# A change to a kernel

A Trainium2 kernel in raw Bass. Each change is traced through the code before it is run; then its result is given, and at the end why.

## The inputs

From the reference program:

~~~python
D_MODEL = 1024
BATCH = 1
SEQ = 512
DEPTH = 2
D_MLSTM = D_MODEL
N_MLSTM_HEADS = 4
MLSTM_HEAD_DIM = D_MLSTM // N_MLSTM_HEADS
D_CONV = D_MODEL
N_CONV_GROUPS = 8
D_MIX = D_MLSTM + D_CONV
D_IN_PROJ = 2 * D_MLSTM + 2 * D_CONV
MLSTM_CONV_K = 4
CONFORMER_CONV_K = 31
CHUNK = 128
D_FF = 4 * D_MODEL
N_ADA = 6
EPS = 1e-6
DEPTH_2 = 1
GRID_W = 64
CTX_LEN = 256
CONV_W = 1024
CONV_K = 3
N_HEADS = 16
HEAD_DIM = 64
ATTN_W = N_HEADS * HEAD_DIM
WIN_ROWS_MAX = 8
WIN_COLS = 16
ROPE_BASE = 10000.0
N_BRANCH = 2
IN_SIZES = [CONV_W] * 4 + [ATTN_W] * 4 + [D_MODEL] * N_BRANCH
IN_COLS = sum(IN_SIZES)
K_OFF = 4 * CONV_W + ATTN_W
V_END = 4 * CONV_W + 3 * ATTN_W
_drawn_inputs = setup_inputs
def setup_inputs(seed=0):
    out = dict(first_inputs(seed))
    for name, value in second_inputs(seed + 1).items():
        if name != "x":
            out[name + "_2"] = value
    return out
def setup_inputs(seed=0):
    import zlib
    import numpy as np
    out = dict(_drawn_inputs(seed))
    spreads = {}
    factors = {'b_conv_m': 4.333,
     'g_mh': 3.238,
     'b_dw': 3.922,
     'b_cn': 7.292,
     'conv_b_2': 8.0,
     'rpb_2': 8.0}
    for name, (base, spread) in spreads.items():
        noise = np.random.default_rng([zlib.crc32(name.encode()), seed]).standard_normal(out[name].shape)
        drawn = base * np.exp(spread * noise) if base else spread * noise
        out[name] = __import__('jax').numpy.asarray(drawn.astype(out[name].dtype))
    for name, factor in factors.items():
        out[name] = (out[name] * factor).astype(out[name].dtype)
    return out
~~~

## The kernel

This version passes the check below. Parts that the changes do not touch are left out, as marked.

~~~python
from collections import deque
from contextlib import ExitStack
import numpy as np
import concourse.bass as bass
from concourse import mybir
F32 = mybir.dt.float32
BF16 = mybir.dt.bfloat16
F32R = mybir.dt.float32r
ALU = mybir.AluOpType
ACT = mybir.ActivationFunctionType
AX = mybir.AxisListType
P = 128
# ... lines 13 to 15 left out
DEPTH = 2
HEADS, HEAD_D = 4, 256
CONV_M, CONV_G = 4, 31
# ... lines 19 to 23 left out
ROWS = T // GRID
# ... lines 25 to 27 left out
CH_COLS = P // ROWS
N_CH = T // P
K_COLS = 32
K_START = [0, 8, 24, 32]
TOEP = 48
RPB_W = 64
# ... lines 34 to 36 left out
RAW, HL, PIECE = 4, 2, 1024
# ... lines 38 to 53 left out
    def mark(self, *key):
        self.count += self.step
        assert self.place.setdefault(key, self.count) == self.count, key
        return self.sem
    def at(self, *key):
        return self.sem, self.place.get(key, 0)
# ... lines 60 to 64 left out
    def wait_ge(self, sem, value):
        if isinstance(self.e, Dry):
            return
        assert value > 0, sem.name
        if self.seen.get(sem.name, 0) < value:
            self.seen[sem.name] = value
            self.engine.wait_ge(sem, value)
# ... lines 72 to 77 stand in the diff
def weight_plan(A):
    plan = []
    def gemm_blocks(key, w, row0, kt, col0, groups, between=(), first=0):
        between = deque(between)
        for g in range(groups):
            for kh in range(kt // 4):
                row = row0 + 512 * ((kh + first) % (kt // 4))
                plan.append(block((key, g, kh), w[row:row + 512, col0 + g * 512:col0 + g * 512 + 512], True))
                if between:
                    plan.append(between.popleft())
        plan.extend(between)
        plan[:] = [b for b in plan if b]
    def gemv_blocks(key, w, g0, g1):
# ... lines 91 to 97 stand in the diff
        for pair in range(4):
            for kh in range(2):
                plan.append(two_ranges((f"glu{l}{pair}", 0, kh),
                                       [w_in[512 * kh:512 * kh + 512, col + 256 * pair:col + 256 * pair + 256]
                                        for col in (GLU_B, GLU_A)]))
                plan.extend(some(1, rest))
        for half in range(2):
            gemm_blocks(f"x_m{l}{half}", w_in, 0, DT, X_M + 512 * half, 1, some(2, rest))
            gemm_blocks(f"z{l}{half}", w_in, 0, DT, Z + 512 * half, 1, some(2, rest))
            for h in (2 * half, 2 * half + 1):
                wq, wk, wv = (A[w][l, h].rearrange("(k p) n -> p k n", p=P) for w in ("w_q", "w_k", "w_v"))
# ... lines 109 to 117 stand in the diff
            q = int(step[-1])
            if step[:2] == "up":
                gemm_blocks(f"{step}_{l}", A["w_ff1"][l], 0, DT, q * 1024, 2, some(4, follow))
            else:
                gemm_blocks(f"{step}_{l}", A["w_ff2"][l], q * 1024, DT, 0, 2, some(4, follow))
    w2 = A["w_in_2"][0]
    for key, col in (("q2", 4096), ("k2", 5120), ("v2", 6144), ("g_b", 9216), ("z_b", 7168)):
        gemm_blocks(key, w2, 0, DT, col, 2)
    gemm_blocks("w_out_attn", A["w_out_attn_2"][0], 0, DT, 0, 2)
    for half in range(2):
        for key, col in (("z_a", 3072), ("b_gate", 0), ("c_gate", 1024), ("x_in", 2048)):
# ... lines 129 to 175 left out
def build(nc, A, out):
    ctx = ExitStack()
    with ctx:
        signals = []
        def signal(name, step=1):
            signals.append(Signal(ctx.enter_context(nc.semaphore(name)), step))
            return signals[-1]
        base = (nc.sbuf_base + 63) // 64 * 64
        n_arena = (nc.sbuf_usable_end - base) // 32 * 32
        ctx.enter_context(nc.sbuf_tensor("arena", [P, n_arena // 4 - 16], F32))
        def at(name, slot, shape, dtype=F32, part=0):
            return nc.alloc_sbuf_tensor_at(name, shape, dtype, offset=base + int(slot * SLOT) + 4 * part)
# ... lines 188 to 190 left out
        raw = [at(f"w_raw{i}", 2 * i, [P, PIECE]) for i in range(RAW)]
# ... lines 192 to 201 left out
        ones = at("ones", 103, [P, P], part=128)
# ... lines 203 to 214 left out
        mod2, mod2c = column(24), column(16)
        s_mix, s_mlp, g_mixo, g_mlpo = ([column(8) for _ in range(DEPTH)] for _ in range(4))
        s_2, s_2c, g_2o = column(8), column(8), column(8)
        cact = column(56)
        stage = at("param_rows", 90, [P, 9, P])
        x_tok = at("x_tok", 80, [P, N_CH, D])
        gemv_row = [at(f"gemv_row{i}", 101 + i, [P, T]) for i in range(2)]
# ... lines 222 to 299 left out
        w_landed = [signal(f"w_landed{i}", 16) for i in range(RAW)]
        first_landed = {blk: signal("w_first_landed{}{}".format(*blk), 16) for blk in w_first}
        first_done = signal("w_first_products")
        raw_free = [ctx.enter_context(nc.semaphore(f"raw_free{i}")) for i in range(RAW)]
        full = signal("bank_full")
        consts, rot_ready = signal("constants"), signal("rotation_ready")
        params_ready, cact_ready = signal("params_ready"), signal("cact_ready")
# ... lines 307 to 312 stand in the diff
        h_tmp, h_hi_ready, h_ready = signal("h_scaled"), signal("h_hi_ready"), signal("h_ready")
        glu_gate, conv_in, pad_ready = signal("glu_gate"), signal("conv_in"), signal("pad_ready")
        tap, tap_product, pool_tap = signal("vector_tap"), signal("tap_product"), signal("pool_tap")
        xm_hi_ready, xm_f, xm_lo_ready = signal("xm_hi_ready"), signal("xm_f"), signal("xm_lo_ready")
        conv4_first = signal("conv4_first_tap")
# ... lines 318 to 353 left out
        plan = weight_plan(A)
        piece_no, n_pieces, slot_of, n_split = {}, 0, {}, 0
        for key, pieces, is_split in plan:
# ... lines 357 to 361 left out
        split_keys = [key for key, _, is_split in plan if is_split]
        split_by_vector = [(key, 0, 1) for key in (*(f"up0_{l}" for l in range(DEPTH)), "glu10", "q2")]
        read_by = {}
        class Banks:
            def __init__(self):
                self.free, self.open, self.ends, self.of, self.before = list(range(8)), {}, [None] * 8, {}, {}
            def take(self, key, drained):
                i = self.free.pop(0)
                if self.ends[i] is not None:
                    before, which = self.ends[i]
# ... lines 372 to 379 stand in the diff
                self.ends[i] = drained
                self.free.append(i)
            def release(self, key):
                self.free.append(self.open.pop(key))
            def close(self, key):
                self.release(key)
                return full.mark(*key)
        class Feed:
            def __init__(self, make):
                self.make, self.next, self.ready, self.pieces = make, 0, set(), 0
            def step(self):
                key, pieces, is_split = plan[self.next]
# ... lines 392 to 423 left out
        class Gemv:
            targets = {"ada0": [(mod[0], 48)], "ada1": [(mod[1], 48)], "mod2": [(mod2, 24), (mod2c, 16)]}
            def __init__(self):
                self.waiting = []
            def goals(self, name, g):
                return [dst for dst, n in self.targets[name] if 4 * g < n]
            def drained(self, name, g):
                return mod_ready, (name, len(self.goals(name, g)) - 1, g)
            def take(self):
                while self.waiting:
                    yield self.waiting.pop(0)
        class Taps:
            def __init__(self, taps, do):
                self.taps, self.do, self.n, self.limit = taps, do, 0, 0
            def run(self, n):
                for _ in range(min(n, self.limit - self.n)):
                    self.do(*self.taps[self.n])
                    self.n += 1
        banks = Banks()
# ... lines 443 to 445 left out
            return (ssum, sq_ring[1], sq_ring[0])[n % 3]
        def half_of(bank, s):
            if s is None:
                return banks.of[bank][:, :], full.at(*bank)
            n = bank[-1]
# ... lines 451 to 458 stand in the diff
                    ps = banks.of[bank] if kh else banks.take(bank, gemv.drained(name, g))
                    c0 = 8 if name == "mod2" else 0
                    pe.wait_ge(*cact_ready.at())
                    pe.wait_ge(*consts.at("cact_pad"))
                    for n in range(2):
                        pe.wait_ge(*w_landed[(p + n) % RAW].at(p + n))
                    for n in range(2):
                        s = (p + n) % RAW
                        for k in range(2):
                            j = 2 * n + k
                            m = pe.e.matmul(ps[32 * j:32 * j + 32, :], cact[:, c0 + 4 * kh + j:c0 + 4 * kh + j + 32],
                                            raw[s][:, 512 * k:512 * k + 512], start=kh == 0, stop=kh == 1)
                        m.then_inc(raw_free[s], 1)
                    if kh:
                        gemv_rows.waiting.append((name, g))
            def first_products(g):
                bank = ("gemv", "ada0", g)
                ps = banks.take(bank, gemv.drained("ada0", g))
                pe.wait_ge(*cact_ready.at())
                pe.wait_ge(*consts.at("cact_pad"))
                for kh in range(2):
                    pe.wait_ge(*first_landed[g, kh].at())
                    for j in range(4):
                        m = pe.e.matmul(ps[32 * j:32 * j + 32, :], cact[:, 4 * kh + j:4 * kh + j + 32],
                                        w_first[g, kh][:, j, :], start=kh == 0, stop=kh == 1)
                m.then_inc(first_done.mark(g), 1)
# ... lines 485 to 490 stand in the diff
                pe.wait_ge(*consts.at("gemv_sel"))
                for n in range(4):
                    m = pe.e.matmul(banks.of[bank][:, w * n:w * n + w], gemv_row[g % 2][:, n * P:(n + 1) * P],
# ... lines 494 to 500 stand in the diff
                for n in range(len(plan_pieces[key])) if pieces is None else pieces:
                    p = piece_no[key] + n
                    pe.wait_ge(raw_free[p % RAW], p // RAW + 1)
            plan_pieces = {key: pieces for key, pieces, _ in plan}
            def three(ps, t, c0, hi, lo, first, last):
                pe.e.matmul(ps, w_lo[t][:, c0:c0 + P], hi, start=first, stop=False, skip_group_check=True)
                pe.e.matmul(ps, w_hi[t][:, c0:c0 + P], lo, start=False, stop=False, skip_group_check=True)
                return pe.e.matmul(ps, w_hi[t][:, c0:c0 + P], hi, start=False, stop=last, skip_group_check=True)
            def gemm_steps(key, group, kt, rhs, bank, drained, ctx_rhs=None, ctx_bank=None, ctx_drained=None,
                           late=False):
                tiles = [4 * group + m for m in range(4)]
                ps = [None if late else banks.take(bank(n), drained(n)) for n in tiles]
# ... lines 513 to 515 left out
                for kh in range(n_kh):
# ... lines 517 to 521 left out
                    for ks in [range(4)] if whole else [range(2), range(2, 4)]:
                        block_ready(blk, range(2) if whole else [ks[0] // 2])
                        for m in range(4):
                            for k in ks:
                                yield
                                if ps[m] is None:
                                    ps[m] = banks.take(bank(tiles[m]), drained(tiles[m]))
# ... lines 529 to 564 left out
            def columns_of_params(which, tiles):
                ps = banks.take(("params", which), (params_ready, (which,)))
                pe.wait_ge(*params_landed.at())
                pe.wait_ge(*consts.at("ident"))
                for n, t in enumerate(tiles):
                    m = pe.e.transpose(ps[:, n * P:(n + 1) * P], stage[:, t, :], ident[:, :])
                m.then_inc(banks.close(("params", which)), 1)
            def mean_square(c):
                ps = banks.take(("mean_square", c), (rstd_ln, (c, 1)))
                pe.wait_ge(*consts.at("ones"))
# ... lines 575 to 582 left out
                m.then_inc(banks.close(("mean_square", c)), 1)
                feed.prefetch()
            def finish_square(c):
                ps = banks.take(("sum_square", c), (rstd_ln, (c, "post", 1)))
                pe.wait_ge(*sq_added.at(c, "post", DT - 1, 1))
                pe.e.matmul(ps[:, :], ones[:, :], ssum[:, :], start=True, stop=True).then_inc(
                    banks.close(("sum_square", c)), 1)
            def finish_half(c, s):
# ... lines 591 to 597 left out
                pe.e.matmul(ps[:, HALF[s]], ones[:, :], sq_ring[1][:, HALF[s]], start=False, stop=True).then_inc(
# ... lines 599 to 616 left out
            def last_group(last, beside_b):
                key, kt, rhs, bank, drained = last
                n_kh = kt // 4
                def take_pairs(s):
                    return [banks.take((*bank(n), s), drained(n + 1, s)) for n in (4, 6)]
# ... lines 622 to 633 left out
                for j in range(2):
# ... lines 635 to 637 left out
                    for two in range(2):
                        block_ready(blk, [two])
                        for m in range(4):
# ... lines 641 to 643 left out
                            if j and two and m % 2:
                                mm.then_inc(banks.close((*bank(4 + m - 1), 0)), 1)
                if pair[1] is None:
                    pair[1] = take_pairs(1)
                for j in range(2):
                    kh = n_kh - 2 + j
                    blk = (key, 1, kh)
                    for m in range(4):
# ... lines 652 to 656 left out
                        if j and m % 2:
                            mm.then_inc(banks.close((*bank(4 + m - 1), 1)), 1)
# ... lines 659 to 663 left out
            def seam(c, last, c2, first, beside=None):
# ... lines 665 to 668 left out
                key, rhs, bank, drained = first
                ps = [banks.take(bank(m), drained(m)) for m in range(4)]
# ... lines 671 to 692 left out
                for m in range(4):
# ... lines 694 to 697 left out
                    mm.then_inc(banks.close(bank(m)), 1)
# ... lines 699 to 702 left out
            def head(l, hd, step):
# ... lines 704 to 707 left out
                if step == 0:
                    for jj in range(2):
# ... lines 710 to 715 left out
                        mt.then_inc(banks.close(("v_t", l, hd, jj)), 1)
# ... lines 717 to 735 left out
                elif step == 3:
# ... lines 737 to 739 left out
                    for i in range(N_CH):
# ... lines 741 to 745 left out
                        m.then_inc(banks.close(("hv", l, hd, i)), 1)
                elif step == 4:
                    for m in range(2):
# ... lines 749 to 752 left out
                        mt.then_inc(banks.close(("h_t", l, hd, m)), 1)
            def conv_norm(l, i, step):
                if step == 0:
                    ps = banks.take(("cn_mean", l, i), (cn_mid, (l, i)))
                    pe.wait_ge(*((pool_tap if i == 7 else tap).at(l, i, CONV_G - 1)))
                    pe.e.matmul(ps[:, :], ones[:, :], conv_acc[i][:, :], start=True, stop=True).then_inc(
                        banks.close(("cn_mean", l, i)), 1)
                elif step == 1:
                    ps = banks.take(("cn_var", l, i), (cn_ln, (l, i)))
                    pe.wait_ge(*cn_sq.at(l, i))
                    pe.e.matmul(ps[:, :], ones[:, :], a_sq[i % 2][:, :], start=True, stop=True).then_inc(
                        banks.close(("cn_var", l, i)), 1)
# ... lines 765 to 768 left out
            def rope_bank(key, n):
                ps = banks.take(("rot", key, n), (rope_sin, (key, n)))
                pe.wait_ge(*rope_raw.at(key, n))
                pe.wait_ge(*rot_ready.at())
                pe.e.matmul(ps[:, :], rot[:, :], raw_t[n % 3][:, :], start=True, stop=True).then_inc(
                    banks.close(("rot", key, n)), 1)
            def layer(l):
# ... lines 776 to 782 stand in the diff
                    gemm(f"x_m{l}{half}", 0, DT, h, lambda n: ("x_m", l, 4 * half + n),
                         lambda n: (conv4_first, (l, 4 * half + n)))
                    gemm(f"z{l}{half}", 0, DT, h, lambda n: ("z", l, 4 * half + n),
                         lambda n: (z_gate, (l, 4 * half + n)))
                    for hd in (2 * half, 2 * half + 1):
# ... lines 788 to 791 left out
                        for s in (2, 0, 1):
                            for m in range(2):
# ... lines 794 to 802 left out
                                mm.then_inc(banks.close(bank), 1)
# ... lines 804 to 812 left out
                mm.then_inc(banks.close(bank), 1)
# ... lines 814 to 819 left out
                pe.wait_ge(*consts.at("gate_sel"))
# ... lines 821 to 831 left out
                m.then_inc(banks.close(("c_col", l)), 1)
# ... lines 833 to 836 left out
                m.then_inc(banks.close(("em_col", l)), 1)
# ... lines 838 to 843 left out
                for what, *which in order:
                    if what == "head":
                        head(l, *which)
                    elif what == "norm":
                        conv_norm(l, *which)
                    elif what == "out":
                        for _ in range(which[0]):
                            next(steps)
                for _ in steps:
                    pass
                c = f"mlp{l}"
                h = h_tile(c)
                seam(f"mix{l}", (f"w_out{l}", 2 * DT, mixed, lambda n: ("w_out", l, n),
                                 lambda n, s: (y_copied, (f"mix{l}", n, s))),
# ... lines 858 to 863 stand in the diff
                        if step[:2] == "up":
                            gemm(f"{step}_{l}", g, DT, h, lambda n: ("up", l, q, n), lambda n: (f_ready, (l, q, n)))
                        else:
                            gemm(f"{step}_{l}", g, DT, f_tile(q), lambda n: ("down", l, q, n),
                                 lambda n: (y_copied, (c, n, 1)) if q == 0 else (y_added, (c, q, n, 1)))
                last = (f"down3_{l}", DT, f_tile(3), lambda n: ("down", l, 3, n),
                        lambda n, s: (y_added, (c, 3, n, s)))
                if l < DEPTH - 1:
                    seam(c, last, f"mix{l + 1}", (f"glu{l + 1}0", h_tile(f"mix{l + 1}"), glu_bank(l + 1, 0),
# ... lines 873 to 876 left out
            def attention_scores(u):
# ... lines 878 to 885 left out
                for t, part in enumerate(PAIR):
                    pe.e.matmul(ps[t][:, NB:], q2[e2][part, i * P:(i + 1) * P], kc[part, e2, :], start=True,
                                stop=True).then_inc(banks.close(("scores2", u, t)), 1)
            def attention_turn(u):
                for t in range(2):
# ... lines 891 to 895 left out
                    m.then_inc(banks.close(("turn", u, t)), 1)
            def attention_values(u):
# ... lines 898 to 908 left out
                if i == N_CH - 1:
                    m.then_inc(banks.close(bank), 1)
                else:
                    m.then_inc(attn_read.mark(u), 1)
            def tile_steps(key, group, rhs, bank, drained):
                feed.both(key, group)
                blocks = [(key, group, kh) for kh in range(2)]
                for part in GATE_PARTS[group]:
                    tiles = [4 * group + m for m in part]
                    ps = [banks.take(bank(n), drained(n)) for n in tiles]
                    for kh, blk in enumerate(blocks):
                        block_ready(blk)
                        for i, m in enumerate(part):
                            for k in range(4):
# ... lines 923 to 929 left out
                                if kh == 1 and k == 3:
                                    read_by[blk, 0] = read_by[blk, 1] = full, bank(tiles[i])
                                    mm.then_inc(banks.close(bank(tiles[i])), 1)
                                yield
                feed.prefetch()
            def out_bank(j):
                for half in range(2):
# ... lines 937 to 941 left out
                    m.then_inc(banks.close(("out", j, half)), 1)
            def second():
# ... lines 944 to 955 left out
                def context(n):
                    if n < DT:
# ... lines 958 to 961 left out
                        m.then_inc(banks.close(("ctx_t", n)), 1)
                    elif 12 <= n < 12 + DT:
# ... lines 964 to 970 left out
                        else:
                            m.then_inc(banks.close(bank), 1)
# ... lines 973 to 977 left out
                def v_bank(n):
                    for half in range(2):
                        ps = banks.take(("v_t2", n, half), (v_ready, (n, half)))
                        pe.wait_ge(*v_copied.at(n, N_CH - 1))
                        for w in range(4):
                            i, rows_half = (4 * half + w) // 2, (4 * half + w) % 2
                            src = v_f[:, i, 4 * rows_half:4 * rows_half + 4, :].rearrange("p r c -> p (r c)")
                            m = pe.e.transpose(ps[:, w * P:(w + 1) * P], src, ident[:, :])
                        m.then_inc(banks.close(("v_t2", n, half)), 1)
                def vc_bank(u2):
# ... lines 988 to 994 left out
                    m.then_inc(banks.close(("vc_t", u2)), 1)
# ... lines 996 to 1026 left out
                for half in range(2):
                    for key, drained in (("z_a", za_silu), ("b_gate", za_gated), ("c_gate", cg_ready),
                                         ("x_in", u_ready)):
                        gemm(f"{key}{half}", 0, DT, h, lambda n: (key, 4 * half + n),
                             lambda n: (drained, (4 * half + n,)))
# ... lines 1032 to 1048 left out
            for f in range(DT):
# ... lines 1050 to 1053 left out
                m.then_inc(banks.close(("x_t", f)), 1)
# ... lines 1055 to 1065 left out
        def scalar_program():
            def feed_piece(key, n, piece, is_split, p):
                s = p % RAW
                if is_split:
                    t = slot_of[key]
                    size = sum(part[1] or PIECE // 2 for part in piece)
                    place = slice(PIECE * n, PIECE * n + size)
                    act.wait_ge(*w_landed[s].at(p))
                    b = split_keys.index(key)
                    if b >= HL:
# ... lines 1076 to 1082 stand in the diff
                for name, g, p in gemv.take():
                    act.wait_ge(raw_free[p % RAW], p // RAW + 1)
                    row_copy(name, g)
            def row_copy(name, g):
                if len(copied) >= 2:
                    act.wait_ge(*full.at("gemv", *copied[-2]))
                copied.append((name, g))
                act.e.activation(gemv_row[g % 2][:, :], banks.of["gemv", name, g][:, :], ACT.Copy).then_inc(
# ... lines 1091 to 1113 left out
            def finish_rstd(key, bank, dst, s=None):
                act.wait_ge(*(full.at(*bank) if s is None else full.at(*bank, s)))
                act.wait_ge(*consts.at("eps"))
                ps, cut = banks.of[bank], HALF[s] if s is not None else slice(0, dst.shape[1])
                dst = ps[:, cut] if dst is None else dst
                act.e.activation(dst, ps[:, cut], ACT.Ln, bias=eps_col, scale=1.0 / D).then_inc(rstd_ln.mark(*key), 1)
                act.wait_ge(*rstd_ln.at(*key))
                act.e.activation(dst, dst, ACT.Exp, scale=-0.5).then_inc(rstd_ready.mark(*key), 1)
            def mean_square(c):
                act.e.preload_act_table_set(LN_EXP)
                for n in range(DT):
# ... lines 1125 to 1132 left out
                    dst = ssum if n == 0 else sq_ring[n % 2]
                    act.e.activation(dst[:, :], x[n], ACT.Square).then_inc(squared.mark(c, n, 1), 1)
# ... lines 1135 to 1234 left out
            def conv_norm(l, i, step):
                p, acc, r = par[l], conv_acc[i][:, :], i % 2
                if step == 0:
                    act.wait_ge(*cn_mid.at(l, i))
                    act.wait_ge(*full.at("gates", l))
                    act.e.activation(a_sq[r][:, :], acc, ACT.Square).then_inc(cn_sq.mark(l, i), 1)
# ... lines 1241 to 1250 left out
                else:
                    act.wait_ge(*cn_scaled.at(l, i))
                    act.e.activation(acc, acc, ACT.Silu, bias=p[:, B_CN + i:B_CN + i + 1]).then_inc(
# ... lines 1254 to 1257 left out
            def layer(l):
# ... lines 1259 to 1268 left out
                def pool_product(i, k):
                    w = p[:, W_DW + 8 * k + i:W_DW + 8 * k + i + 1]
                    src = a_pad[i][:, k:k + T]
# ... lines 1272 to 1295 left out
                waiting = []
# ... lines 1297 to 1312 left out
                def silu_xc(keep):
                    while len(waiting) > keep:
                        n = waiting.pop(0)
                        j = n % 4
                        acc = acc4[j][:, :]
# ... lines 1318 to 1450 left out
            def second():
# ... lines 1452 to 1571 left out
                waiting = []
                def cv_hi(keep):
                    while len(waiting) > keep:
                        n = waiting.pop(0)
                        act.wait_ge(*conv3.at(n, "gated"))
                        act.e.activation(cv[n][0][:, :], ac[n % 4][:, :], ACT.Copy).then_inc(cv_hi_ready.mark(n), 1)
                for half in range(2):
# ... lines 1579 to 1581 left out
                    gemm(f"x_in{half}", 0, DT, lambda n: waiting.append(4 * half + n), lambda: cv_hi(1))
# ... lines 1583 to 1624 left out
            act.e.activation(cact[:, 0:24], par2[:, 72:96], ACT.Silu).then_inc(cact_ready.mark(), 1)
# ... lines 1626 to 1633 left out
            first_row(1)
            for l in range(DEPTH):
                layer(l)
            second()
        def attn_free(n):
# ... lines 1639 to 1645 stand in the diff
                    w = len(goals)
                    b = par2[:, 4 * g:4 * g + 4] if name == "mod2" else par[int(name[-1])][:, 4 * g:4 * g + 4]
                    dve.wait_ge(*full.at("gemv", name, g))
                    dve.wait_ge(*params_ready.at(1))
                    for a, dst in enumerate(goals):
# ... lines 1651 to 1663 stand in the diff
                        if pump:
# ... lines 1665 to 1671 stand in the diff
                dve.wait_ge(*col_step.latest())
                dve.e.tensor_tensor(dst, dst, g, ALU.mult).then_inc(col_step.mark(name, 1), 1)
            def gate_columns(dst, g, gt, name):
                dve.wait_ge(*mod_ready.latest())
                dve.e.tensor_tensor(dst, gt, g, ALU.mult).then_inc(col_step.mark(name, 2), 1)
            def modulate(c, s, sh, half=None, beside=None, split=None):
# ... lines 1678 to 1686 left out
                for n in range(DT):
# ... lines 1688 to 1690 left out
                    dve.e.scalar_tensor_tensor(mod_tmp[n % 4][:, cut], x[n][:, cut], s[:, n:n + 1], root,
                                               ALU.mult, ALU.mult).then_inc(h_tmp.mark(c, n, i), 1)
# ... lines 1693 to 1703 left out
            def residual(c, tiles, ready, g, old, half=None):
# ... lines 1705 to 1712 left out
                for n in range(DT):
                    dve.wait_ge(*ready(n, 1 if n < 4 else i))
                    dve.e.scalar_tensor_tensor(tiles[n][:, cut], tiles[n][:, cut], g[:, n:n + 1], root, ALU.mult,
                                               ALU.mult).then_inc(res_prod.mark(c, n, i), 1)
# ... lines 1717 to 1719 left out
            def seam(c, last, n_kh, evac, ready, g, old, c2, first, s2, sh):
# ... lines 1721 to 1730 left out
                def split():
                    blk = (first, 0, 1)
                    for n in range(2):
# ... lines 1734 to 1736 left out
                        dve.e.tensor_tensor(w_lo[t][:, place], raw[r][:, :], w_hi[t][:, place].bitcast(F32),
                                            ALU.subtract).then_inc(raw_free[r], 1)
# ... lines 1739 to 1745 left out
            def head(l, hd, step):
# ... lines 1747 to 1749 left out
                if step == 2:
                    for j in range(N_CH):
                        dve.wait_ge(*scores_done.at(l, hd, j))
                        dve.wait_ge(*p_exp.at(l, hd, j))
                        dve.e.scalar_tensor_tensor(pt[j][:, :], head_scores[l, hd][j], float(HEAD_D) ** -0.5,
                                                   pt[j][:, :], ALU.mult, ALU.mult).then_inc(p_done.mark(l, hd, j), 1)
                elif step == 3:
                    def normalise(i):
# ... lines 1758 to 1761 left out
                        dve.e.tensor_scalar(y_t2[r][:, i, :], banks.of["hv", l, hd, i][:, 0:HEAD_D], mv[:, 0:1],
                                            col[:, 2:3], ALU.subtract, ALU.mult).then_inc(y_normed.mark(l, hd, i), 1)
                    for i in range(N_CH):
# ... lines 1765 to 1781 left out
                        dve.e.scalar_tensor_tensor(col[:, 1:2], col[:, 0:1], EPS, col[:, 0:1], ALU.mult,
                                                   ALU.mult).then_inc(hv_step.mark(l, hd, i, "eps"), 1)
# ... lines 1784 to 1788 left out
                elif step == 5:
                    for m in range(2):
# ... lines 1791 to 1793 left out
                        dve.e.scalar_tensor_tensor(hm[m], banks.of["h_t", l, hd, m][:, :], p[:, G_MH + n:G_MH + n + 1],
                                                   sig_z[n][:, :], ALU.mult, ALU.mult).then_inc(
                            hm_gated.mark(l, hd, m), 1)
            def conv_norm(l, i, step):
                p, acc = par[l], conv_acc[i][:, :]
# ... lines 1799 to 1802 left out
                elif step == 1:
                    dve.wait_ge(*cn_rstd.at(l, i))
                    dve.e.scalar_tensor_tensor(acc, acc, p[:, G_CN + i:G_CN + i + 1], a_rstd[i % 2][:, :], ALU.mult,
                                               ALU.mult).then_inc(cn_scaled.mark(l, i), 1)
            def layer(l):
                c, p = f"mix{l}", par[l]
                if l == 0:
                    scale_columns(s_mix[l], p[:, G_PRE_MIX:G_PRE_MIX + 8], mod[l][:, 8:16], c)
                    gemv.waiting += [("ada0", 0), ("ada0", 1)]
# ... lines 1812 to 1814 left out
                def vector_tap(i, k):
                    w = p[:, W_DW + 8 * k + i:W_DW + 8 * k + i + 1]
                    src, acc = a_pad[i][:, k:k + T], banks.of["conv", l, i % 2][:, :]
                    if k == 0:
# ... lines 1819 to 1821 left out
                        elif banks.before["conv", l, i]:
                            before, which = banks.before["conv", l, i]
                            dve.wait_ge(*before.at(*which))
                        m = dve.e.tensor_scalar(acc, src, w, p[:, B_DW + i:B_DW + i + 1], ALU.mult, ALU.add)
                    else:
                        dve.wait_ge(*tap.at(l, i, k - 1))
                        last = k == CONV_G - 1
# ... lines 1829 to 1833 left out
                def glu_a(n):
# ... lines 1835 to 1837 left out
                    dve.e.tensor_tensor(a_pad[n][:, CONV_G - 1:], banks.of["glu_a", l, n][:, :], sig_b[n % 4][:, :],
                                        ALU.mult).then_inc(conv_in.mark(l, n), 1)
# ... lines 1840 to 1847 left out
                def x_m(n):
                    xf, acc = x_f[n % 3][:, :], acc4[n % 4][:, :]
# ... lines 1850 to 1994 left out
            def second():
# ... lines 1996 to 2093 left out
                waiting = []
# ... lines 2095 to 2173 left out
        def pool_program():
# ... lines 2175 to 2227 left out
            def layer(l):
# ... lines 2229 to 2241 left out
                waiting = []
# ... lines 2243 to 2302 left out
            def second():
# ... lines 2304 to 2326 left out
                def make_bias(e2, v):
                    for t in range(2):
# ... lines 2329 to 2334 left out
                        src = toep[t][:, ::-1, end - K_COLS + 1:end + 1][:, :, ::-1]
# ... lines 2336 to 2399 left out
        def sync_program():
            issued = [0]
            every = [piece for _, pieces, _ in plan for piece in pieces]
            def issue(limit):
                while issued[0] < min(limit, len(every)):
# ... lines 2405 to 2409 left out
                    for n, (off, size, src) in enumerate(parts):
                        if size is None:
                            dst = raw[s][:, :].rearrange("p (k n) -> p k n", k=2)[:, :, off:off + 256]
                        else:
                            dst = raw[s][:, off:off + size].rearrange("p (k n) -> p k n", k=src.shape[1])
# ... lines 2415 to 2423 left out
            def load_toeplitz(hd):
# ... lines 2425 to 2428 left out
                for qr in range(ROWS):
                    src = bass.AP(t.tensor, (hd * (2 * ROWS - 1) + qr) * RPB_W, [[1, CH_COLS], [RPB_W, ROWS], [1, TOEP]])
# ... lines 2431 to 2530 left out
def param_rows(v):
    rows = np.zeros((9 * P, P), np.float32)
# ... lines 2533 to 2558 left out
def kernel(**inputs):
# ... lines 2560 to 2569 left out
    A = {name: nc.dram_tensor(f"in_{name}", a.shape, mybir.dt.from_np(a.dtype), kind="ExternalInput").ap()
# ... lines 2571 to 2575 left out
~~~

## The check

Each version is built for the chip and then run in the instruction-level simulator with its race detector on. The run must end, and the outputs must be finite and agree with the reference within bounds. A version can fail by a data race, a semaphore race, a deadlock, NaN or inf, wrong values, a read of memory that it has not written, or a refusal by the build. The simulator fills memory that was never written with NaN and refuses most reads of bytes that still belong to an earlier tile. The race detector takes semaphore waits and drains, with what follows from them, as order. Queue order serves between TensorE's matmuls and transposes, except in the row-tile case below; on another engine it does not order a compute instruction's write after an earlier compute instruction's read, whatever the distance. It also counts as data races, when nothing orders them, two engines on one PSUM bank and 32-partition quadrant, reads included; two matmuls from different row tiles of one tiling mode into one bank and quadrant; and two Pool instructions in which different Q7 cores both read or both write the same 16 partitions, the cores being counted from each operand's start partition. A wait on an engine's compute instruction covers its earlier compute instructions. Most reads of SBUF or PSUM bytes last written under another tensor's name are refused, padding included.

## Change 1, to the kernel above

~~~diff
--- before.py
+++ after.py
@@ -72,6 +72,8 @@
 def block(key, src, is_split):
     src = src.rearrange("(k p) n -> p k n", p=P)
     return key, [[(0, PIECE, src[:, k:k + 2, :])] for k in (0, 2)], is_split
+def by_vector(name, g):
+    return name == "ada1" or name == "ada0" and g >= 10
 def two_ranges(key, srcs):
     parts = [(256 * i, src.rearrange("(k p) n -> p k n", p=P)) for i, src in enumerate(srcs)]
     return key, [[(col, None, src[:, k:k + 2, :]) for col, src in parts] for k in (0, 2)], True
@@ -91,7 +93,7 @@
         return [block((key, g, kh), w[kh * 512:kh * 512 + 512, g * 512:g * 512 + 512], False)
                 for g in range(g0, g1) for kh in range(2)]
     for l in range(DEPTH):
-        rest = deque(gemv_blocks("ada0", A["w_ada"][0], 4, 12) if l == 0 else [])
+        rest = deque(gemv_blocks("ada0", A["w_ada"][0], 4, 10) if l == 0 else [])
         def some(n, of):
             return [of.popleft() for _ in range(min(n, len(of)))]
         w_in = A["w_in"][l]
@@ -109,9 +111,10 @@
                 plan.append(((f"qkv{l}", h, 0), [[(0, 512, wq), (512, 512, wk)], [(0, 512, wv)]], True))
         gemm_blocks(f"w_out{l}", A["w_out"][l], 0, 2 * DT, 0, 2, first=2)
         if l == 0:
-            follow = gemv_blocks("ada1", A["w_ada"][1], 0, 12)
+            follow = gemv_blocks("ada0", A["w_ada"][0], 10, 12) + gemv_blocks("ada1", A["w_ada"][1], 0, 11)
         else:
-            follow = [b for gemv in gemv_blocks("mod2", A["w_mod_2"][0], 0, 6) for b in (gemv, None)]
+            follow = gemv_blocks("ada1", A["w_ada"][1], 11, 12)
+            follow += [b for gemv in gemv_blocks("mod2", A["w_mod_2"][0], 0, 6) for b in (gemv, None)]
         follow = deque(follow)
         follow.extendleft([None] * 2)
         for step in MLP_ORDER:
@@ -307,6 +310,7 @@
         x_even, x_odd, x_new = signal("x_even"), signal("x_odd"), signal("x_new")
         block_read, w_hi_ready = signal("block_read"), signal("w_hi_ready")
         row_copied, mod_ready = signal("gemv_row_copied"), signal("mod_ready")
+        gemv_step = signal("gemv_step")
         squared, sq_added, sq_read = signal("squared"), signal("square_added"), signal("square_read")
         rstd_ln, rstd_ready = signal("rstd_ln"), signal("rstd_ready")
         col_step, res_prod = signal("column_step"), signal("residual_product")
@@ -372,8 +376,8 @@
                     pe.wait_ge(*before.at(*which))
                 self.ends[i], self.open[key], self.of[key] = drained, i, psum[i]
                 return psum[i]
-            def hold(self, key, i):
-                self.free.remove(i)
+            def hold(self, key):
+                i = self.free.pop(0)
                 self.open[key], self.of[key], self.before[key] = i, psum[i], self.ends[i]
             def give_back(self, key, drained):
                 i = self.open.pop(key)
@@ -451,8 +455,10 @@
             pair = (*bank[:-1], n - n % 2, s)
             return banks.of[pair][:, HALF[n % 2]], full.at(*pair)
         order = mixer_order()
+        parts_of = [[(key[0], key[1]) for key, _, is_split in plan if not is_split and key[2] == 1 and by_vector(*key[:2])
+                     and (key[:2] == ("ada1", 11)) == bool(l)] for l in range(DEPTH)]
         def tensor_program():
-            gemv, gemv_rows = Gemv(), Gemv()
+            gemv, gemv_rows, made, due = Gemv(), Gemv(), Gemv(), Gemv()
             def gemv_products():
                 for name, g, kh, p in gemv.take():
                     bank = ("gemv", name, g)
@@ -485,6 +491,22 @@
             def gemv_columns():
                 for name, g in gemv_rows.take():
                     row_columns(name, g)
+                for name, g in due.take():
+                    made_columns(name, g)
+                due.waiting += made.take()
+            def made_columns(name, g):
+                bank = ("gemv", name, g)
+                ps = banks.take(bank, gemv.drained(name, g))
+                p = piece_no[name, g, 1] + 1
+                pe.wait_ge(raw_free[p % RAW], p // RAW + 1)
+                pe.wait_ge(*consts.at("ones"))
+                for n in range(4):
+                    m = pe.e.matmul(ps[:, n:n + 1], gemv_row[g % 2][:, n * P:(n + 1) * P], ones[:, 0:1], start=True,
+                                    stop=True)
+                m.then_inc(banks.close(bank), 1)
+                for l in range(DEPTH):
+                    if (name, g) == parts_of[l][-1]:
+                        banks.give_back(("gemv_sum", l), gemv.drained(name, g))
             def row_columns(name, g):
                 bank, w = ("gemv", name, g), len(gemv.goals(name, g))
                 pe.wait_ge(*row_copied.at(name, g))
@@ -494,7 +516,12 @@
                                     gemv_sel[:, 0:w], start=True, stop=True)
                 m.then_inc(banks.close(bank), 1)
             def feed_piece(key, n, piece, is_split, p):
-                if not is_split and n == 0:
+                if is_split:
+                    return
+                if by_vector(*key[:2]):
+                    if key[2] == 1 and n == 1:
+                        made.waiting.append(key[:2])
+                elif n == 0:
                     gemv.waiting.append((*key, p))
             feed = Feed(feed_piece)
             def block_ready(key, pieces=None):
@@ -776,7 +803,7 @@
                 c = f"mix{l}"
                 h = h_tile(c)
                 for u in range(2):
-                    banks.hold(("conv", l, u), 6 + u)
+                    banks.hold(("conv", l, u))
                 for pair in range(1 if l else 0, 4):
                     gemm(f"glu{l}{pair}", 0, DT, h, glu_bank(l, pair), glu_drained(l, pair))
                 for half in range(2):
@@ -858,6 +885,7 @@
                      c, (f"up0_{l}", h, lambda n: ("up", l, 0, n), lambda n: (f_ready, (l, 0, n))))
                 def f_tile(q):
                     return lambda k: (f1[q % 2][k][0][:, :], f1[q % 2][k][1][:, :], f_ready.at(l, q, k))
+                banks.hold(("gemv_sum", l))
                 for step in MLP_ORDER:
                     q = int(step[-1])
                     for g in range(1 if step == "up0" else 0, 1 if step == "down3" else 2):
@@ -1076,7 +1104,7 @@
                         before, which = read_by[split_keys[b - HL], n]
                         act.wait_ge(*before.at(*which))
                     act.e.activation(w_hi[t][:, place], raw[s][:, 0:size], ACT.Copy).then_inc(w_hi_ready.mark(p), 1)
-                elif key[2] == 1 and n == 1:
+                elif key[2] == 1 and n == 1 and not by_vector(*key[:2]):
                     gemv.waiting.append((*key[:2], p))
             gemv, copied = Gemv(), []
             def gemv_copy():
@@ -1639,7 +1667,43 @@
             e2, i = work[n]
             return full.at("attn", e2) if i == N_CH - 1 else attn_read.at(n)
         def vector_program():
-            gemv = Gemv()
+            gemv, products, made, due = Gemv(), Gemv(), Gemv(), Gemv()
+            rows = []
+            def gemv_products():
+                for name, g, kh, p in products.take():
+                    l = 0 if (name, g) in parts_of[0] else 1
+                    acc = banks.of["gemv_sum", l][:, :]
+                    for n in range(4):
+                        r, i = (p + n // 2) % RAW, 4 * kh + n
+                        src = raw[r][:, 512 * (n % 2):512 * (n % 2) + 512]
+                        dve.wait_ge(*w_landed[r].at(p + n // 2))
+                        if n % 2:
+                            dve.wait_ge(*gemv_step.at(name, g, i - 1))
+                        elif i:
+                            last = p + n // 2 - 1
+                            dve.wait_ge(raw_free[last % RAW], last // RAW + 1)
+                        dst = acc
+                        if i == 0 and (name, g) == parts_of[l][0]:
+                            before, which = banks.before["gemv_sum", l]
+                            dve.wait_ge(*before.at(*which))
+                        if i == 7:
+                            if len(rows) >= 2:
+                                dve.wait_ge(*full.at("gemv", *rows[-2]))
+                            rows.append((name, g))
+                            made.waiting.append((name, g))
+                            dst = gemv_row[g % 2][:, :]
+                        if i:
+                            m = dve.e.scalar_tensor_tensor(dst, src, cact[:, i:i + 1], acc, ALU.mult, ALU.add)
+                        else:
+                            m = dve.e.tensor_scalar(dst, src, cact[:, 0:1], None, ALU.mult)
+                        if n % 2:
+                            m.then_inc(raw_free[r], 1)
+                        else:
+                            m.then_inc(gemv_step.mark(name, g, i), 1)
+            def late_add():
+                gemv.waiting += due.take()
+                gemv_add()
+                due.waiting += made.take()
             def gemv_add():
                 for name, g in gemv.take():
                     goals = gemv.goals(name, g)
@@ -1651,13 +1715,19 @@
                         dve.e.tensor_tensor(dst[:, 4 * g:4 * g + 4], banks.of["gemv", name, g][:, a:4 * w:w], b,
                                             ALU.add).then_inc(mod_ready.mark(name, a, g), 1)
             def feed_piece(key, n, piece, is_split, p):
-                if not is_split and key[2] == 1 and n == 1:
+                if is_split:
+                    return
+                if by_vector(*key[:2]):
+                    if n == 0:
+                        products.waiting.append((*key, p))
+                elif key[2] == 1 and n == 1:
                     gemv.waiting.append(key[:2])
             feed = Feed(feed_piece)
             def gemm(key, group, kt, evac=None, pump=None):
                 n_kh = kt // 4
                 for kh in range(n_kh):
                     feed.need((key, group, kh))
+                    gemv_products()
                     for m in range(4):
                         if kh == n_kh - 1 and m and evac:
                             evac(4 * group + m - 1)
@@ -1665,7 +1735,7 @@
                             pump(kh)
                 if evac:
                     evac(4 * group + 3)
-                gemv_add()
+                late_add()
             def scale_columns(dst, g, sc, name):
                 dve.wait_ge(*mod_ready.latest())
                 dve.e.tensor_scalar(dst, sc, 1.0, None, ALU.add).then_inc(col_step.mark(name, 0), 1)
~~~

### Trace

1. Hunks in order.
 - `by_vector` names ada0 groups 10 and 11 and all of ada1.
 - The weight plan moves ada0 10 and 11 into layer 0's MLP and ada1 11 into layer 1's MLP.
 - A new semaphore `gemv_step` is added.
 - `hold` pops the first free bank instead of bank 6 or 7.
 - `parts_of` lists the vector-made groups per layer.
 - TensorE gets `made_columns`, which reads `gemv_row` against a ones column and later gives back `gemv_sum`. Its `feed_piece` no longer queues these blocks for `gemv_products`.
 - The conv banks are held by the new `hold`, and a bank `gemv_sum` is held before the MLP loop.
 - ScalarE stops copying rows for these groups.
 - VectorE gets `gemv_products` (raw slots, cact, PSUM acc, `gemv_row`, `raw_free`, `gemv_step`) and `late_add`.

2. Plan counts. Layer 0 `follow` has 2 None, 4 ada0 blocks and 22 ada1 blocks, 28 in all. Eight steps of `some(4, follow)` take up to 32. Layer 1 has 2 None, 2 blocks and 24 from mod2 with None, again 28. Everything is placed. `gemm_blocks` puts one `between` entry after each split block, so a step reads Gk0, b, Gk1, b, G'k0, b, G'k1, b. Two consecutive gemv blocks therefore always have a split block of two pieces between them.

3. Arithmetic. For block kh, i = 4*kh + n. Piece p + n//2 holds rows 2*(n//2) and the next, and `src` takes half n%2. So i = 0..7 covers the eight 128-row parts with `cact[:, i:i+1]`. Partition sums follow: `gemv_row[:, n*128:...]` as stationary against `ones[:, 0:1]` gives column n, and `gemv_add` with w = 1 reads `[:, 0:4:1]`. Values agree if the order holds.

4. Operands. `scalar_tensor_tensor` takes raw from SBUF and acc from PSUM: one PSUM tensor input, which is legal. The pointer scalar is a [P, 1] column. The fp32 write to PSUM is legal. A start in partition 0 for all inputs raises no quadrant trouble.

5. Order within one block. i=1 waits `gemv_step.at(name, g, 0)`. i=2 has last = p + 1 - 1 = p, and waits `raw_free[p % RAW]` for p//RAW + 1, which i=1 itself increments. i=3 waits `gemv_step` for 2. All four are chained.

6. Order from kh 0 to kh 1. Let kh 0 be pieces 40 and 41, the split block 42 and 43, and kh 1 pieces 44 and 45. At i=4, n=0 and last = 44 + 0 - 1 = 43. The wait is `raw_free[3]` >= 11, the split piece, whose increment does not come from the printed vector `feed_piece` (`if is_split: return`). i=3 incremented `raw_free[1]` for piece 41. `w_landed` of 44 follows the freeing of piece 40, made by i=1, if the loader waits only for its slot's previous piece; the loader's wait is in left-out lines. That does not reach i=3. Since the two None entries align things so that kh 0 runs at the need of a Gk1 block, the evacuations of that group come between i=3 and i=4. Their self-waits, in unseen lines, might cover i=3. This one stays open.

7. Order from one group to the next. Take ada0 11, then ada1 0. The step is G0k0, 11k0, G0k1, 11k1, G1k0, a0k0, G1k1, a0k1. With 11k1 at pieces 44 and 45, G1k0 is 46 and 47, and a0k0 is 48 and 49. i=7 of group 11 executes `scalar_tensor_tensor(gemv_row, src, cact, acc)`: it reads acc and increments `raw_free[1]` for piece 45. i=0 of a0 executes `tensor_scalar(dst, src, cact[:, 0:1], None, ALU.mult)` with dst = acc: it overwrites the same PSUM bank. Which wait separates them?
 - `if n % 2` is false and `elif i` is false at i=0, so neither the step wait nor the `raw_free` wait is emitted.
 - The `before` wait is only for `parts_of[l][0]`, which a0 is not.
 - `w_landed[0].at(48)` remains. Piece 48 reuses slot 0, freed for piece 44 by i=5. Piece 45's free, from i=7, is what the load of piece 49 needs, one piece later.
 
 So that wait proves i=5 finished, not i=7.

8. Can something between them supply it? If 11k1's products run at `feed.need` of G1k0 (kh = 0) and a0k0's at `feed.need` of G1k1 (kh = 1), both are in the same `gemm` call. With n_kh = 2, `evac` is guarded by `kh == n_kh - 1`, so no evacuation would lie between, and `late_add` runs only after the loop. Only `pump(kh)` could intervene, if given. The same shape recurs for nearly every later group of ada1. VectorE queue order is not accepted for a write after an earlier read, so with nothing between them the read of acc by i=7 and the write by i=0 are unordered. The Trainium skill's Vector page likewise says the DRAIN between ops is not a data-visibility fence.

9. `gemv_row`. ada0 10 writes row 0 with `len(rows) < 2`, hence no wait. The earlier reader is TensorE's `row_columns` for ada0 8. VectorE's `gemv_add` waited `full.at("gemv", "ada0", 8)` long before, which covers it. ada0 11 has no wait either, and `full.at("gemv", "ada0", 9)` covers its row 1; the rows after it wait `full` of `rows[-2]`, and groups alternate parity, so slot reuse is right. ScalarE's mod2 rows come after several blocks, behind `raw_free` increments from TensorE queued after `made_columns`.

10. Deadlock. `made_columns` waits `raw_free` of the last piece, incremented by i=7. It is issued one gemm later through `due`, and VectorE adds one gemm later as well. `rows[-2]` needs `full` of a group two back, at least two gemms' worth of delay at one group every two blocks. A gemm has two blocks, thus one group per gemm. Row g waits for the columns of g-2: TensorE takes those in the gemm after the products, and its own work then needs weights behind VectorE's current pieces only by the raw ring. The two-stage delay is tight, but `made` to `due` to columns gives g-2 in the gemm before that of g's last product. No cycle is shown.

11. Banks. `hold` keeps one bank in the MLP, until `made_columns` of the layer's last vector-made group gives it back, leaving seven meanwhile. `seam` and `last_group` take four or so. A shortage would raise in `pop(0)`, but nothing printed forces it. The conv k=0 tap waits `banks.before`, so the moved conv banks are guarded.

12. Weighing. The strongest fault is the write of `gemv_sum` at i=0 after the unwaited read at i=7 of the group before, on every schedule of the printed lines. The i=4 wait on the wrong piece is a second candidate of the same kind. A bank shortage or a deadlock is less likely. The forecast is a data race reported in layer 0's MLP.

Verdict before the run: it fails with a data race (chance of passing: 24 in 100).

### Result

The version failed with a data race.

~~~text
RaceCondition: Single-core race (core 0)
READ(bank3) without proper synchronization with prior op WRITE(bank3) which is DVE instruction #533, but this READ is only synchronized with DVE instructions through #532.
Prior Instruction I-17730 : DVE TensorScalarPtr wait:S[gemv_step]>=2 out=[dt.float32@bank3_set:[[512, 128], [1, 512]]] in=[dt.float32@w_raw3_52_set+512:[[1024, 128], [1, 512]], dt.float32@columns_69_set+227:[[384, 128], [1, 1]], dt.float32@bank3_set:[[512, 128], [1, 512]]] op0=AluOpType.mult reverse0=False op1=AluOpType.add reverse1=False apply_transpose=False is_tensor_scalar_addr=False is_scalar_tensor_tensor=True is_tensor_tensor_scan=False negate_second_output=False  update:S[raw_free3]++1
Current Instruction I-17733 : DVE TensorScalarPtr wait:S[raw_free1]>=23 out=[dt.float32@bank3_set:[[512, 128], [1, 512]]] in=[dt.float32@w_raw2_51_set:[[1024, 128], [1, 512]], dt.float32@columns_69_set+228:[[384, 128], [1, 1]], dt.float32@bank3_set:[[512, 128], [1, 512]]] op0=AluOpType.mult reverse0=False op1=AluOpType.add reverse1=False apply_transpose=False is_tensor_scalar_addr=False is_scalar_tensor_tensor=True is_tensor_tensor_scan=False negate_second_output=False  update:S[gemv_step]++1
~~~

## Trying a fix

Step 6 left this open: #533 is i=3 of ada0 group 10 (column 227, `gemv_step` >= 2), freeing piece 87. I-17733 is i=4 (column 228, p = 90), waiting for piece 89, `raw_free1` >= 23. It needs piece 87, `raw_free3` >= 22. Step 7's i=0 needs the previous i=7 likewise.

~~~diff
--- before.py
+++ after.py
@@ -1669,5 +1669,5 @@
         def vector_program():
             gemv, products, made, due = Gemv(), Gemv(), Gemv(), Gemv()
-            rows = []
+            rows, freed = [], []
             def gemv_products():
                 for name, g, kh, p in products.take():
@@ -1680,6 +1680,6 @@
                         if n % 2:
                             dve.wait_ge(*gemv_step.at(name, g, i - 1))
-                        elif i:
-                            last = p + n // 2 - 1
+                        elif freed:
+                            last = freed[-1]
                             dve.wait_ge(raw_free[last % RAW], last // RAW + 1)
                         dst = acc
@@ -1698,4 +1698,5 @@
                             m = dve.e.tensor_scalar(dst, src, cact[:, 0:1], None, ALU.mult)
                         if n % 2:
+                            freed.append(p + n // 2)
                             m.then_inc(raw_free[r], 1)
                         else:
~~~

Each even i now waits for the increment of the preceding odd i, across blocks and groups, so both the read at i=4 and the overwrite at i=0 are ordered. The awaited increments come from earlier VectorE instructions, so no deadlock arises. The remaining risk is a hidden fault: left-out lines may form the MLP gate columns before the moved groups 10 and 11 arrive, or use them under a wait that no longer covers them. Passing is more likely than not. Chance of passing: 71 in 100.

The patched version passed the check.

The run confirms that the three edits together pass, though not on a chip. They cure the fault: i=4 waits for the write it reads, and a later group's i=0 for i=7's read. No part of the change is given up. The i=0 half was not tested alone. The forecast's "Each even i now waits" has one exception: at i=0 of ada0 10, `freed` is empty. Its remark on gate columns guessed at left-out lines.

## Why change 1 failed

The deciding rule is the stated check: waits and drains give order, and queue order is said to serve only between TensorE instructions, except across row tiles. A PSUM accumulator that each VectorE instruction reads and writes thus needs a wait or a drain between one step and the next, block boundaries included. Before the change these groups were summed by TensorE in its `gemv_products`, with `start=kh == 0, stop=kh == 1`, where queue order was enough.

On a chip it is unclear. The Vector page says DRAIN does not make same-engine read-after-write safe, but its stale cases are a scalar operand and a tail read, not a same-index pass over 512 PSUM words.

The trace in hindsight. The data race was forecast rightly, but step 12 ranked the i=7 to i=0 overwrite of step 7 first, while the message names i=3 to i=4. Step 6 had found exactly that wait on the wrong piece and left it open; the result closes it. Step 6's "the evacuations of that group come between i=3 and i=4" is likely false, since the ids I-17730 and I-17733 leave room for little but waits. It rested on left-out feed code, as does step 8's placing of the products at the needs of G1k0 and G1k1, and with it the claim that no evacuation lies between. Step 12's "on every schedule of the printed lines" is therefore too strong.

Step 7's order of blocks in the plan, and the lack at i=0 in `gemv_products` of any wait for the previous i=7, do follow from the printed lines. The patched version adds a wait there, but no run showed that pair racing. The 28 entries in both layers, and pieces 44 and 45 freed by i=5 and i=7, are right. The patched version's pass settles the doubts on banks and deadlock in steps 10 and 11.

To carry over. When a VectorE accumulation is split over blocks that other pieces may separate, compute at each block boundary and each restart which instruction increments the awaited semaphore; p - 1 is the chain's own last piece only if the blocks are adjacent.
